# A change to a kernel

A Trainium2 kernel in raw Bass. Each change is traced through the code before it is run; then its result is given, and at the end why.

## The inputs

From the reference program:

~~~python
D_MODEL = 1024
BATCH = 1
SEQ = 128
DEPTH = 1
DEC_BATCH = 1
DEC_SEQ = 256
PAST_LEN = 128
GRID_W = 64
D_MIX = D_MODEL
D_RNN = D_MIX // 2
D_FOURIER = D_MIX - D_RNN
RNN_HEADS = 8
RNN_HEAD_DIM = D_RNN // RNN_HEADS
CONV_W = 4
CONV_LEFT = 2
RG_C = 8.0
FOURIER_GROUPS = 4
FOURIER_GROUP_DIM = D_FOURIER // FOURIER_GROUPS
D_IN = 2 * D_RNN + D_FOURIER
N_GROUPS = 4
EXPERTS_PER_GROUP = 4
N_EXPERTS = N_GROUPS * EXPERTS_PER_GROUP
TOP_K = 2
D_EXPERT = D_MODEL // 2
ALPHA = (2.0 * DEPTH) ** 0.25
BETA = (8.0 * DEPTH) ** -0.25
LN_EPS = 1e-5
N_MOD = 6
kernel_name = "hybrid_rglru_fnet_hmoe_flow_step"
~~~

The reference program's inputs, by name, type and shape:

~~~text
x_prompt: float32 [1, 128, 1024]
x_sample: float32 [1, 256, 1024]
state_rglru: float32 [1, 1, 2, 512]
c: float32 [1, 1024]
c_ctx: float32 [1024]
ln_in_g: float32 [1024]
ln_in_b: float32 [1024]
w_ada: float32 [1, 1024, 6144]
b_ada: float32 [1, 6144]
w_in: float32 [1, 1024, 1536]
conv_w: float32 [1, 4, 512]
conv_b: float32 [1, 512]
rg_wa: float32 [1, 2, 8, 64, 64]
rg_ba: float32 [1, 2, 512]
rg_wi: float32 [1, 2, 8, 64, 64]
rg_bi: float32 [1, 2, 512]
rg_lam: float32 [1, 2, 512]
fn_w: float32 [1, 4, 128, 128]
fn_b: float32 [1, 512]
w_out: float32 [1, 1024, 1024]
ln1_g: float32 [1, 1024]
ln1_b: float32 [1, 1024]
router_g_w: float32 [1, 1024, 4]
router_g_b: float32 [1, 4]
router_e_w: float32 [1, 1024, 16]
router_e_b: float32 [1, 16]
ex_w_gate: float32 [1, 16, 1024, 512]
ex_w_up: float32 [1, 16, 1024, 512]
ex_w_down: float32 [1, 16, 512, 1024]
ln2_g: float32 [1, 1024]
ln2_b: float32 [1, 1024]
~~~

## The kernel

This version passes the check below. Parts that the changes do not touch are left out, as marked.

~~~python
from contextlib import ExitStack
import numpy as np
import concourse.bass as bass
from concourse import mybir
F32 = mybir.dt.float32
F32R = mybir.dt.float32r
BF16 = mybir.dt.bfloat16
I32 = mybir.dt.int32
ALU = mybir.AluOpType
ACT = mybir.ActivationFunctionType
AX = mybir.AxisListType
P = 128
D = 1024
KD = D // P
# ... lines 15 to 17 left out
NT = TOK // P
# ... lines 19 to 21 left out
NE = 16
NG = 4
EPG = NE // NG
FE = D // 2
KF = FE // P
GRID_W = 64
ALPHA = 2.0 ** 0.25
LN_EPS = 1e-5
W = SEQ + 3 + LAT + 1
TC = [0, SEQ + 3, SEQ + 3 + P]
SEG = [(0, SEQ), (SEQ + 3, LAT)]
SEGC = [(0, SEQ), (SEQ, LAT)]
XW = W + 3
UNIT = 4096
RING = 6
SLOTS = 7
NP1 = 17
HALF = P // 2
CAP = P
PASSES = TOK // CAP
NSLOT = 2 * TOK
HS = NSLOT // 2
XCOL = NSLOT + CAP
# ... lines 45 to 51 stand in the diff
C_COD4 = C_COD16 + 16
C_SUM = C_COD4 + 4
C_ROW = C_SUM + NG + NE
C_SEG = C_ROW + 4
C_IOTA = C_SEG + 3 * NE
NCONST = C_IOTA + NSLOT
F_CH, F_CTX, F_LAT = 0, 256, 512
F_TRI = F_LAT + 2 * 512
NDFT = F_TRI + 2 * P
A_C, A_CTX, A_BADA, A_LNG, A_LNB, A_CW, A_CB, A_L1G, A_L1B, NA = 0, 8, 16, 64, 72, 80, 96, 100, 108, 116
B_BA, B_BI, B_LAM, B_ST, B_FB, NB = 0, 8, 16, 24, 32, 36
SH1, SC1, G1, SH2, SC2, G2 = range(6)
def constants():
    c = np.zeros((P, NCONST), np.float32)
    c[:, C_ID:C_ID + P] = np.eye(P)
    c[:, C_IOTA:C_IOTA + NSLOT] = np.arange(NSLOT)
    c[:, C_COD16:C_COD16 + NE] = NE - np.arange(NE)
    c[:, C_COD4:C_COD4 + NG] = NG - np.arange(NG)
    c[:, C_ROW] = np.arange(P) % HALF
    for pb in range(PASSES):
# ... lines 72 to 89 left out
    freqs = (1.0 / (10000.0 ** (np.arange(q, dtype=np.float32) / q))).astype(np.float32)
    k = np.arange(GRID_W, dtype=np.float32)[:, None] * freqs[None]
    pos = np.concatenate([np.sin(k), np.cos(k)], axis=-1).astype(np.float32)
    return c, f, pos
def build(nc, t):
    ctx = ExitStack()
    with ctx:
        def sem(name):
            return ctx.enter_context(nc.semaphore(name))
        def at(name, off, shape, dt=F32):
            return nc.alloc_sbuf_tensor_at(name, shape, dt, offset=off)
        base = (nc._sbuf_addr_for_side("left") + 31) // 32 * 32
        RB = UNIT * 4
        ring = [at(f"ring{s}", base + s * RB, [P, UNIT]) for s in range(RING)]
        o = base + RING * RB
        xn = at("xn", o, [P, NT, D])
        o += NT * D * 4
        place = [o]
        def keep(name, shape, dt=F32):
            n = int(np.prod(shape[1:])) * (2 if dt == BF16 else 4)
# ... lines 110 to 126 stand in the diff
        ab = at("ab", place[0] + 32, [P, 2])
        spl = keep("spl", [P, 6, 8])
        stat = keep("stat", [P, NT, 16])
        selq = keep("selq", [P, 4], F32R)
        stin = keep("stin", [P, 16])
        small = keep("small", [P, 8])
        pw = keep("pw", [P, 2, NT])
        wk = keep("wk", [P, 2, NT])
        comb = keep("comb", [P, NT, NE])
        totoff = keep("totoff", [P, 2, NE])
        io = keep("io", [P, 1 + PASSES, NE])
        cnt = keep("cnt", [P, 1 + NE + PASSES * NE], I32)
        rowid = keep("rowid", [P, 2, NT], I32)
        wr = keep("wr", [P, KD, 32])
        rb = keep("rb", [P, NG + NE])
        lg = keep("lg", [P, NT, NG + NE])
        router0 = place[0]
        rt = keep("rt", [P, 8, NT, NE])
        oh5 = at("oh5", router0, [P, NT, NG + NE])
        mark5 = at("mark5", router0 + 256, [P, NT, NG + NE])
        top5 = at("top5", router0 + 512, [P, 2, NT, 5])
        stq = at("stq", place[0], [P, 24])
        rs = keep("rs", [P, 12, NT])
        seltmp = at("seltmp", router0, [P, TOK])
        A0 = place[0]
        bg1 = at("bg1", A0 + 10240, [P, D])
        g1p = at("g1p", A0 + 14336, [P, 2, 512], F32R)
        lgT = at("lgT", A0, [P, TOK])
        tmp2 = at("tmp2", A0 + 10240, [P, 2, D])
        h2T = at("h2T", A0 + 18432, [P, KD, TOK])
        h2H = at("h2H", A0 + 30720, [P, NT, D], F32R)
        h2L = at("h2L", A0 + 43008, [P, NT, D], F32R)
        B0 = A0 + 39296
        rows0 = A0 + 55680
        end = rows0 + 8 * D * 4
        assert end <= base + nc.sbuf_bytes_remaining
        sel = at("sel", A0, [P, NT, NSLOT], F32R)
        Prow = at("Prow", A0 + 9216, [P, 2, TOK])
        selA = at("selA", A0 + 26624, [P, 2, HS])
        xTa = at("xTa", A0 + 12288, [P, KD // 2, XCOL])
        xTb = at("xTb", rows0, [P, KD // 2, XCOL])
        assert 12288 + KD // 2 * XCOL * 4 <= 26624 and KD // 2 * XCOL * 4 <= 16384
        xs = [at("xs0", A0 + 26624, [P, KD, CAP]), at("xs1", A0 + 30720, [P, KD, CAP])]
        sg = at("sg", A0 + 34816, [P, FE])
        hid = at("hid", A0 + 36864, [P, FE])
        hTs = at("hTs", A0 + 38912, [P, KF, CAP])
        selT = [at("selT0", A0 + 40960, [P, TOK], F32R), at("selT1", A0 + 70016, [P, TOK], F32R)]
        y12 = at("y12", A0 + 43008, [P, NT, D])
# ... lines 175 to 180 stand in the diff
        ring.append(at("ring6", rows0 + 4 * D * 4, [P, UNIT]))
        g2r = at("g2r", rows0 + 4 * D * 4, [P, 2, D])
        ln2 = at("ln2", rows0 + 6 * D * 4, [P, 2, D])
        hT = at("hT", B0, [P, KD, W])
        mixT = at("mixT", B0 + 6272, [P, CR, TOK])
        rtmp = at("rtmp", B0 + KD * W * 4, [P, 2, W])
        assert KD * W * 4 + 2 * W * 4 <= RB and 6272 + CR * TOK * 4 <= KD * W * 4 and B0 + RB == rows0
        o = B0 + RB
        gr = at("gr", o, [P, CR, W]); o += CR * W * 4
        xf = at("xf", o, [P, FG, W]); o += FG * W * 4
        Z = at("Z", o, [P, 2, NT, 2 * P]); o += 2 * NT * 2 * P * 4
        mixed = at("mixed", o, [P, FG, 2, P]); o += 2 * P * 4
        fnw = at("fnw", o, [P, FG, P]); o += FG * P * 4
        dft = at("dft", o, [P, NDFT]); o += NDFT * 4
        hfb = at("hfb", o, [P, 2, W]); o += 2 * W * 4
        assert o <= end
        rows = at("rows", rows0, [P, 4, D])
        o = A0
        gtmp = at("gtmp", o, [P, 3, 4, W])
        pos = at("pos", o, [P, NT, D // 2])
        o += max(3 * 4 * W * 4, 2 * D * 4)
        xc = at("xc", o, [P, CR, W]); o += CR * W * 4
        xpad = at("xpad", o, [P, CR, XW + 1]); o += CR * (XW + 1) * 4
        lnin = at("lnin", A0, [P, 2, D])
        yfs = at("yfs", o, [P, CR, TOK])
        wbd = at("wbd", o, [P, 16, P]); o += 16 * P * 4
        assert o <= B0, (o, B0)
        rowA = at("rowA", B0 + 2 * RB, [P, P])
        rowB = at("rowB", B0 + 2 * RB + P * 4, [P, P])
        PS = ctx.enter_context(nc.psum_tensor("PS", [P, 8, 512], F32))
        s = {n: sem(n) for n in (
            "const_in iota_in rowA_in rowB_in lnin_in wbd_in smallw_in ln1_in ln2_in rtr_in cols_ps "
            "cols_sb cond_done zeroed ln_xhat xT_ps xT_sb mrow_sb modT_ps mod_sb h_done win_ps win_sb "
            "conv_done gate_ps gate_act rec_v mult_done q_done ta_done sq_done scan_done gelu_t gelu_th "
            "gelu_done yr_done mixed_ps mixed_sb z_ps z_sb f_ps yf_sb g1p_done row_ps row_sb mix_ps x1n "
            "x1_done mod2_done xh_ps ev_act ev_dve h2b_ps x1T_sb x1b_ps h2hi h2lo h2T_sb bg1_in part_ps lgT_sb lg_ps assign_done gap_done rank_ps route_done "
            "pos_pool p1_used state_done st_ps st_row st_out tri_done dve_step act_step pool_step "
            "pw_done selA_done sel_done prow_ps prow_sb disp_ps disp_sb tail0 io_done comb_done "
            "unit_used xs_ready sg_done silu_done hid_done ht_ps hts_done yh_done yl_done selA2 selT_done "
# ... lines 220 to 226 stand in the diff
        ring_in = [sem(f"ring_in{k}") for k in range(SLOTS)]
        def unit3(buf, n=512):
            return buf[:, :].rearrange("p (k n) -> p k n", n=n)
        def need(eng, name, value):
            if isinstance(value, int) and value <= 0:
                return
            eng.wait_ge(s[name], value)
        def p1_loaded(eng, u):
# ... lines 235 to 241 stand in the diff
        wout = t["w_out"][0].rearrange("(k p) n -> p k n", p=P)
        p1_units = ([(ada, SH1 * D), (ada, SC1 * D), (win, 0), (ada, SH1 * D + 512), (ada, SC1 * D + 512)]
                    + [(win, 1024), (win, 512)]
                    + [(ada, G1 * D), (ada, G1 * D + 512), (ada, SH2 * D), (ada, SH2 * D + 512),
                       (wout, 0), (ada, G2 * D + 512), (ada, SC2 * D), (ada, SC2 * D + 512),
                       (wout, 512), (ada, G2 * D)])
        WIN_UNIT = [2, 5, 6]
        CONSUMED = [0, 1, 3, 4, 2, 7, 8, 5, 9, 10, 6, 13, 14, 11, 15, 16, 12]
        ISSUED = [0, 1, 2, 3, 4, 5, 6, 7, 9, 10, 8, 13, 14, 11, 15, 16, 12]
        WOUT_UNIT = [11, 15]
        PIECES = [[(0, 0, 512), (1, 512, 512)], [(2, 0, 512), (3, 512, 512)], [(4, 0, 512), (5, 512, 256), (1, 768, 256)]]
        def consumed(u):
            return CONSUMED.index(u) + 1
        GATE_WITHIN = {5: 1, 6: 3, 7: 4, 8: 6}
        GATE_AFTER = {4: 0, 5: 2, 7: 5, 8: 7}
        ADA = [(SH1, 0), (SC1, 0), (SH1, 1), (SC1, 1), (G1, 0), (G1, 1), (SH2, 0), (SH2, 1), (SC2, 0), (SC2, 1),
               (G2, 0), (G2, 1)]
        ADA_UNIT = [0, 1, 3, 4, 7, 8, 9, 10, 13, 14, 16, 12]
        GA, GB, GG1, GD, GE = range(5)
# ... lines 261 to 286 left out
        def used(eng, v):
            need(eng, "unit_used", v + 1)
        def tokens_of(eng, e):
            return eng.value_load(cnt[0:1, 1 + e:2 + e], min_val=0, max_val=TOK)
        def fork(eng, n, few, many):
            with eng.If(n > HALF):
# ... lines 293 to 297 left out
        def overflow(eng, most, body, before=None, after=None):
# ... lines 299 to 327 left out
        def _(sp):
            for i in range(NT):
                tokens = t["x_prompt"][0] if i == 0 else t["x_sample"][0, (i - 1) * P:i * P]
                sp.dma_start(xn[:, i, :], tokens).then_inc(x_in[i], 16)
                for h in range(2):
                    src = t["pos"][2 * (i - 1) + h].partition_broadcast(HALF) if i else t["pos"]
                    sp.dma_start(pos[HALF * h:HALF * (h + 1), i, :], src).then_inc(pos_in[i], 16)
            for u in ISSUED:
                src, c0 = p1_units[u]
                if u >= RING:
                    sp.wait_ge(s["p1_used"], consumed(u - RING))
                dst, k0 = unit3(ring[(u + 1) % RING]), 0
                if u in half_in:
                    k0 = KD // 2
                    sp.dma_start(dst[:, 0:k0, :], src[:, 0:k0, c0:c0 + 512]).then_inc(half_in[u], 16)
                sp.dma_start(dst[:, k0:, :], src[:, k0:, c0:c0 + 512]).then_inc(ring_in[(u + 1) % RING], 16)
                if u == 6:
                    sp.wait_ge(s["zeroed"], 1)
                    for gi, n in enumerate(("rg_wa", "rg_wi")):
# ... lines 347 to 351 left out
                if u == 8:
                    sp.dma_start(cst[:, C_IOTA:], t["const"][:, C_IOTA:]).then_inc(s["iota_in"], 16)
            for v, e, j in [order[v] for v in (2, 3, RING, 0, 4, 5, 1)] + order[SLOTS:]:
# ... lines 355 to 363 left out
                if v == 1:
                    sp.dma_start(slot_rows[:, :], t["empty"].partition_broadcast(EMPTY + 16)).then_inc(s["empty_in"], 16)
            sp.wait_ge(s["unit_used"], NU - SLOTS + 1)
            for r, n in enumerate(("ln2_g", "ln2_b")):
# ... lines 368 to 370 left out
            def again(k, pb, e):
                sp.wait_ge(s["ov_acc"], k * NT + 1)
                for j in range(3):
                    w = experts[j][:, bass.ds(e, 1)]
# ... lines 375 to 378 left out
            for i in range(NT):
                dst = t["y_prompt"][0] if i == 0 else t["y_sample"][0, (i - 1) * P:i * P]
                for n, (c0, w_) in enumerate(((0, D),) if i < NT - 1 else ((0, 512), (512, 512))):
                    sp.wait_ge(s["fin_done"], i + n + 1)
                    sp.dma_start(dst[:, c0:c0 + w_], y12[:, i, c0:c0 + w_]).then_inc(s["out_done"], 16)
            sp.wait_ge(s["out_done"], 16 * (NT + 1))
        @block.scalar
        def _(act):
            n_step = [0]
            def root(n):
                i = n % NT
                act.wait_ge(s["var_done"], n + 1)
                act.activation(stat[:, i, 13:14], stat[:, i, 13:14], ACT.Sqrt).then_inc(s["root_done"], 1)
# ... lines 392 to 396 left out
            act.dma_start(cst[:, 0:C_IOTA], t["const"][:, 0:C_IOTA]).then_inc(s["const_in"], 16)
            act.dma_start(rowB[0:NB, :], t["colsB"]).then_inc(s["rowB_in"], 16)
            def decay():
                act.wait_ge(s["cols_sb"], 1)
                for q, c0 in enumerate((A_CTX, A_C)):
# ... lines 402 to 406 left out
            def ada_rows(g):
# ... lines 408 to 412 left out
                act.copy(mrow[:, :], PS[:, SUM_BANK[g], :]).then_inc(s["mrow_sb"], 1)
            def x_cols(i):
                if i == 0:
                    act.wait_ge(s["zeroed"], 3)
                for hf in range(2):
                    act.wait_ge(s["xT_ps"], 2 * i + hf + 1)
                    act.copy(hT[:, 4 * hf:4 * hf + 4, TC[i]:TC[i] + P],
# ... lines 420 to 459 left out
            for w in range(12):
                if w == 10:
                    act.wait_ge(s["state_done"], 8)
                    for r, n in enumerate(("ln_in_g", "ln_in_b")):
# ... lines 464 to 467 left out
                if w == 4:
                    act.wait_ge(s["mixed_ps"], 1)
                    for h in range(2):
                        last = act.copy(mixed[:, :, h, :], PS[:, 6 + h, :].rearrange("p (g j) -> p g j", j=P))
# ... lines 472 to 481 left out
                src = PS[:, w % 4, 0:W]
                if w < 4:
                    act.copy(xpad[:, c, 2:2 + W], src).then_inc(s["win_sb"], 1)
                elif w < 8:
                    act.copy(xf[:, c, :], src).then_inc(s["win_sb"], 1)
                else:
                    act.copy(gr[:, c, :], src).then_inc(s["win_sb"], 1)
# ... lines 489 to 492 left out
                if w >= 8:
                    act.wait_ge(s["z_ps"], c + 1)
                    act.copy(Z[:, c % 2, 0:2, :], PS[:, 6, :].rearrange("p (i n) -> p i n", n=256))
                    act.copy(Z[:, c % 2, 2, :], PS[:, 7, 0:256]).then_inc(s["z_sb"], 1)
# ... lines 497 to 499 left out
            act.copy(tri_ones[:, :, :], dft[:, F_TRI:].rearrange("p (a n) -> p a n", n=P)).then_inc(s["tri_done"], 1)
            act.wait_ge(s["yr_done"], CR)
            for k, n in enumerate(("ln1_g", "ln1_b")):
# ... lines 503 to 515 left out
            def h2_high(i):
                act.wait_ge(s["h2b_ps"], i + 1)
                act.copy(by_chunk(h2H[:, i, :]), by_row(token_ps(i))).then_inc(s["h2hi"], 1)
# ... lines 519 to 534 left out
            act.copy(lgT[:, 0:2 * P], PS[:, 0, 0:2 * P]).then_inc(s["lgT_sb"], 1)
# ... lines 536 to 540 left out
            act.wait_ge(s["x1b_ps"], 1)
            act.copy(xn[:, NT - 1, :], PS[:, 4:6, :].rearrange("p a n -> p (a n)")).then_inc(s["x1_done"], 1)
            ada_rows(GE)
            def x_out(n):
                h, k = n // KD, n % KD
                act.wait_ge(s["disp_ps"], n + 1)
                dst = (xTa if k < KD // 2 else xTb)[:, k % (KD // 2), h * HS:(h + 1) * HS]
                act.copy(dst, PS[:, 4 + n % 4, 0:HS]).then_inc(s["disp_sb"], 1)
            act.wait_ge(s["x1n"], NT + 1)
            for n in range(2 * KD):
                if n == KD // 2:
                    act.wait_ge(s["prow_ps"], 1)
                    act.copy(Prow[:, :, :], PS[:, 0:2, 0:TOK]).then_inc(s["prow_sb"], 1)
                    act.wait_ge(s["x1_done"], NT)
                x_out(n)
                if n == KD + 1:
                    act.wait_ge(s["gap_done"], 1)
                    act.activation(mark5[:, :, 2 * NG:3 * NG], mark5[:, :, NG:2 * NG], ACT.Exp).then_inc(s["pos_pool"], 1)
                    act.activation(rs[:, 9, :], rs[:, 8, :], ACT.Exp).then_inc(s["pos_pool"], 1)
            act.wait_ge(s["route_done"], 1)
# ... lines 561 to 583 stand in the diff
                off = offs[e] = act.value_load(cnt[0:1, 1 + NE + e:2 + NE + e], min_val=0, max_val=NSLOT)
                dst = xs[e % 2]
                if e == 1:
                    act.wait_ge(s["disp_sb"], 2 * KD)
                    act.wait_ge(s["sel_done"], 2 * NT)
                    act.wait_ge(s["tail0"], 1)
                if e >= 3:
                    used(act, unit(e - 2, 1))
                def few():
                    act.copy(dst[:, 0:KD // 2, 0:HALF], xTa[:, :, bass.ds(off, HALF)])
                    act.copy(dst[:, KD // 2:, 0:HALF], xTb[:, :, bass.ds(off, HALF)]).then_inc(s["xs_ready"], 1)
                def many():
                    act.copy(dst[:, 0:KD // 2, :], xTa[:, :, bass.ds(off, CAP)])
                    act.copy(dst[:, KD // 2:, :], xTb[:, :, bass.ds(off, CAP)]).then_inc(s["xs_ready"], 1)
                fork(act, n, few, many)
            def gate_tanh(e):
                used(act, unit(e, 0))
                need(act, "hid_done", e)
                fork(act, counts[e],
                     lambda: act.activation(sg[:, 0:FE // 2], PS[:, gate_bank(e), 0:FE // 2], ACT.Tanh, scale=0.5)
                     .then_inc(s["sg_done"], 1),
                     lambda: act.activation(sg[:, :], PS[:, gate_bank(e), :], ACT.Tanh, scale=0.5).then_inc(s["sg_done"], 1))
            def hid_out(e):
                act.wait_ge(s["ht_ps"], e + 1)
                if e:
                    used(act, unit(e - 1, 2))
                fork(act, counts[e],
                     lambda: act.copy(hTs[:, 0:2, :], PS[:, turn_bank(e), 0:2 * P].rearrange("p (c n) -> p c n", n=P))
                     .then_inc(s["hts_done"], 1),
                     lambda: act.copy(hTs[:, :, :], PS[:, turn_bank(e), :].rearrange("p (c n) -> p c n", n=P))
                     .then_inc(s["hts_done"], 1))
# ... lines 615 to 621 stand in the diff
                fork(act, counts[e],
                     lambda: act.copy(dst[:, 0:512], PS[:, 3, :]).then_inc(s["yh_done"], 1),
                     lambda: act.copy(dst[:, :], PS[:, 3:5, :].rearrange("p a n -> p (a n)")).then_inc(s["yh_done"], 1))
            counts[0] = tokens_of(act, 0)
            offs[0] = act.value_load(cnt[0:1, 1 + NE:2 + NE], min_val=0, max_val=NSLOT)
            x_in(1)
            gate_tanh(0)
            def g2_copy(n):
                if n == 0:
                    used(act, unit(NE - 2, 0))
                act.wait_ge(s["g2_ps"], n + 1)
                act.copy(g2r[:, n // 2, (n % 2) * 512:(n % 2 + 1) * 512], PS[:, 7, :]).then_inc(s["g2_sb"], 1)
            most = most_of(act)
            for e in range(LAST - 1):
                gate_tanh(e + 1)
                if e == G2_AT:
                    g2_copy(0)
                hid_out(e)
                if e == G2_AT:
                    g2_copy(1)
# ... lines 642 to 644 left out
                (rows_out if e < BY_ROWS else y_out)(e)
# ... lines 646 to 651 left out
            def again(k, pb, e):
                off = act.value_load(cnt[0:1, bass.ds(pb * NE + e + 1 + NE, 1)], min_val=0, max_val=NSLOT)
                act.wait_ge(s["ov_acc"], k * NT + 1)
                act.copy(xs[0][:, 0:KD // 2, :], xTa[:, :, bass.ds(off, CAP)])
                act.copy(xs[0][:, KD // 2:, :], xTb[:, :, bass.ds(off, CAP)]).then_inc(s["ov_xs"], 1)
# ... lines 657 to 659 left out
                act.copy(hTs[:, :, :], PS[:, 2, :].rearrange("p (c n) -> p c n", n=P)).then_inc(s["ov_hts"], 1)
                act.wait_ge(s["ov_y"], k + 1)
                act.copy(yh[:, :], PS[:, 3:5, :].rearrange("p a n -> p (a n)")).then_inc(s["ov_yh"], 1)
# ... lines 663 to 666 left out
        def _(dve):
# ... lines 668 to 675 left out
            def norm_var(x, st):
# ... lines 677 to 679 left out
                dve.tensor_scalar(st[:, 13:14], st[:, 13:14], LN_EPS, None, ALU.add).then_inc(s["var_done"], 1)
            def norm_root(st):
                n_norm[0] += 1
                dve.wait_ge(s["root_done"], n_norm[0])
# ... lines 684 to 687 left out
            def silu_cond():
# ... lines 689 to 691 left out
                for q, c0 in enumerate((A_CTX, A_C)):
# ... lines 693 to 695 left out
                dve.tensor_copy(cond32[:, :, 6:8], cond[:, :, :]).then_inc(s["cond_done"], 1)
# ... lines 697 to 745 left out
            def modulate(hf):
# ... lines 747 to 757 left out
                for k in range(k0, k0 + 4):
                    for q, (c0, n) in enumerate(SEG):
# ... lines 760 to 779 left out
            for b in range(2):
# ... lines 781 to 790 left out
                for it in range(4 * b, 4 * b + 4):
                    c, d = it // 2, it % 2
                    for n, (c0, m) in enumerate(SEG):
# ... lines 794 to 812 left out
            link(dve.tensor_copy(g1p[:, 0, :], mrow[:, :]))
            dve.tensor_tensor(g1p[:, 1, :], mrow[:, :], g1p[:, 0, :].bitcast(F32), ALU.subtract).then_inc(s["g1p_done"], 1)
# ... lines 815 to 844 left out
            for i in range(NT):
                st, q = stat[:, i, :], (1 if i else 0)
                for n, (bank, c0, w_) in enumerate(PIECES[i]):
# ... lines 848 to 866 left out
                dve.tensor_scalar(st[:, 13:14], st[:, 13:14], LN_EPS, None, ALU.add).then_inc(s["var_done"], 1)
# ... lines 868 to 933 left out
            def pick(m):
                h, i = m // NT, m % NT
                need(dve, "sel_done", m - 1)
                dve.tensor_scalar(selA[:, m % 2, :], cst[:, C_IOTA + h * HS:C_IOTA + (h + 1) * HS], pw[:, 0, i:i + 1],
                                  None, ALU.is_equal).then_inc(s["selA_done"], 1)
            def pick2(m):
                h, i = m // NT, m % NT
                dve.wait_ge(s["selA_done"], m + 1)
                dve.scalar_tensor_tensor(out=sel[:, i, h * HS:(h + 1) * HS], in0=cst[:, C_IOTA + h * HS:C_IOTA + (h + 1) * HS],
# ... lines 943 to 967 left out
            for j, oh in enumerate((oh1, oh2)):
# ... lines 969 to 972 left out
            link(dve.tensor_scalar(inv, pw[:, :, :], totoff[:, 1, BY_ROWS:BY_ROWS + 1], None, ALU.is_ge))
# ... lines 974 to 976 left out
            dve.tensor_tensor(rowid[:, :, :], pw[:, :, :], inv, ALU.add).then_inc(s["rowid_done"], 1)
# ... lines 978 to 985 left out
            dve.tensor_copy(strow[0:8, :], PS[0:8, 1, 0:P]).then_inc(s["st_row"], 1)
# ... lines 987 to 991 left out
            link(dve.reciprocal(wk[:, 0, :], total))
            link(dve.tensor_tensor(wk[:, 1, :], wk[:, 0, :], ratio, ALU.mult))
            step(dve.tensor_tensor(rt[:, 6], oh1, wide(wk[:, 0, :], NE), ALU.mult))
            link(dve.tensor_tensor(rt[:, 7], oh2, wide(wk[:, 1, :], NE), ALU.mult))
            dve.tensor_tensor(comb[:, :, :], rt[:, 6], rt[:, 7], ALU.add).then_inc(s["comb_done"], 1)
# ... lines 997 to 1013 left out
            def hidden(e):
                used(dve, unit(e, 1))
                dve.wait_ge(s["silu_done"], e + 1)
                need(dve, "ht_ps", e)
                fork(dve, counts[e], lambda: hid_part(up_bank(e), 0).then_inc(s["hid_done"], 1),
                     lambda: (hid_part(up_bank(e), 0), hid_part(up_bank(e), 1).then_inc(s["hid_done"], 1)))
            def choose(e):
                if e == BY_ROWS:
                    dve.wait_ge(s["io_done"], 1 + PASSES)
                    dve.wait_ge(s["prow_sb"], 1)
                    dve.wait_ge(s["comb_done"], 1)
                    dve.wait_ge(s["disp_sb"], 2 * KD)
                n = e - BY_ROWS
                need(dve, "selT_done", n)
                need(dve, "c_ps", NT * (n - 1))
                def rows_of(q):
                    dve.tensor_scalar(seltmp[:, :], Prow[:, 0, :], io[:, q, e:e + 1], None, ALU.is_equal)\
                        .then_inc(s["selA2"], 1)
                    dve.wait_ge(s["selA2"], n + 1)
                    dve.scalar_tensor_tensor(out=selT[e % 2][:, :], in0=Prow[:, 1, :], scalar=io[:, q, e:e + 1],
                                             in1=seltmp[:, :], op0=ALU.is_equal, op1=ALU.add).then_inc(s["selT_done"], 1)
                fork(dve, counts[e], lambda: rows_of(0), lambda: rows_of(1))
            def y_low(e):
                dve.wait_ge(s["yh_done"], e - BY_ROWS + 1)
                high, low = y_parts(e)
                fork(dve, counts[e],
                     lambda: dve.tensor_tensor(low[:, 0:512], PS[:, 3, :], high[:, 0:512].bitcast(F32), ALU.subtract)
# ... lines 1041 to 1066 stand in the diff
            def slot_marks():
                dve.wait_ge(s["st_out"], 16)
                dve.wait_ge(s["modT_ps"], COL_COUNT[GE])
                link(dve.tensor_scalar(slotd[:, :, :], pw[:, :, :], totoff[:, 1, LAST:], None, ALU.subtract))
                number = cst[:, C_IOTA:C_IOTA + P]
                for i in range(NT):
                    link(dve.tensor_scalar(selt[:, i, :], number, slotd[:, 0, i:i + 1], None, ALU.is_equal))
                    dve.scalar_tensor_tensor(out=selt[:, i, :], in0=number, scalar=slotd[:, 1, i:i + 1], in1=selt[:, i, :],
                                             op0=ALU.is_equal, op1=ALU.add).then_inc(s["slot_done"], 1)
            def slot_copy():
                counts[LAST] = tokens_of(dve, LAST)
                dve.wait_ge(s["slot_ps"], 1)
                dve.tensor_copy(ab[:, :], PS[:, 7, 0:2]).then_inc(s["ab_sb"], 1)
            def slot_gates():
                dve.wait_ge(s["ab_sb"], 1)
                dve.wait_ge(s["g2_sb"], 4)
                used(dve, unit(LAST - 1, 1))
                def rows_of(n):
                    for h in range(2):
                        r = slice(n * h, n * (h + 1)) if n < P else slice(0, P)
# ... lines 1087 to 1090 left out
                        r = slice(n * h, n * (h + 1)) if n < P else slice(0, P)
                        out = g2x[r, 0:512] if n < P else g2x[:, 512 * h:512 * (h + 1)]
                        dve.wait_ge(s["g2x_part"], 2)
                        dve.scalar_tensor_tensor(out=out, in0=g2r[r, 0, 512 * h:512 * (h + 1)], scalar=ab[r, 1:2], in1=out,
                                                 op0=ALU.mult, op1=ALU.add).then_inc(s["g2x_done"], 1)
                fork(dve, counts[LAST], lambda: rows_of(HALF), lambda: rows_of(P))
            def scale_last():
                used(dve, unit(LAST, 2))
                dve.wait_ge(s["g2x_done"], 2)
                fork(dve, counts[LAST],
                     lambda: dve.tensor_tensor(gz[:, 0:512], PS[:, 3, :], g2x[:, 0:512], ALU.mult).then_inc(s["z_done"], 1),
                     lambda: dve.tensor_tensor(gz[:, :], PS[:, 3:5, :].rearrange("p a n -> p (a n)"), g2x[:, :], ALU.mult)
                     .then_inc(s["z_done"], 1))
            most = most_of(dve)
            silu(0)
            hidden(0)
            for e in range(LAST - 1):
                silu(e + 1)
                if e > BY_ROWS:
                    gather(e - 1, 0)
# ... lines 1111 to 1125 stand in the diff
            gather(LAST - 2, 0)
            slot_copy()
            gather(LAST - 2, 1)
            slot_gates()
            y_low(LAST - 1)
            gather(LAST - 2, 2)
            choose(LAST)
            silu(LAST)
            gather(LAST - 1, 0)
            gather(LAST - 1, 1)
            hidden(LAST)
            gather(LAST - 1, 2)
            dve.wait_ge(s["x1_done"], NT)
            settle(1)
            settle(2)
            scale_last()
            def from_ps():
                dve.wait_ge(s["c_ps"], NT * (NE - BY_ROWS))
                for i in range(NT):
                    dve.tensor_copy(halves(y12[:, i, :]), both(REST[i])).then_inc(s["ov_back"], 1)
                dve.wait_ge(s["ov_back"], NT)
                dve.nop().then_inc(s["ov_acc"], 1)
            def to_ps():
                for i in range(NT):
                    dve.tensor_copy(both(REST[i]), halves(y12[:, i, :])).then_inc(s["ov_back"], 1)
                dve.wait_ge(s["ov_back"], 2 * NT)
            def again(k, pb, e):
# ... lines 1153 to 1159 left out
                row = io[:, bass.ds(pb + 1, 1), bass.ds(e, 1)].rearrange("p a b -> p (a b)")
# ... lines 1161 to 1167 left out
                for i in range(NT):
                    dve.wait_ge(s["ov_c"], k * NT + i + 1)
                    dve.wait_ge(s["ov_acc"], k * NT + i + 1)
                    dve.scalar_tensor_tensor(out=gsum[:, :], in0=PS[:, 5:7, :].rearrange("p a n -> p (a n)"),
                                             scalar=comb[:, i, bass.ds(e, 1)], in1=g2r[:, 1 if i else 0, :],
                                             op0=ALU.mult, op1=ALU.mult).then_inc(s["ov_part"], 1)
                    dve.wait_ge(s["ov_part"], k * NT + i + 1)
                    dve.tensor_tensor(y12[:, i, :], y12[:, i, :], gsum[:, :], ALU.add).then_inc(s["ov_acc"], 1)
                dve.wait_ge(s["ov_acc"], k * NT + NT + 1)
            overflow(dve, most, again, from_ps, to_ps)
            def rest_var(i):
                st = stat[:, i, :]
                dve.wait_ge(s["c_ps"], NT * (LAST - BY_ROWS) + i + 1)
# ... lines 1181 to 1183 left out
                dve.tensor_scalar(st[:, 13:14], st[:, 13:14], LN_EPS, None, ALU.add).then_inc(s["var_done"], 1)
            def spread(i):
                st, m = stat[:, i, :], y12[:, i, :]
# ... lines 1187 to 1201 left out
        def _(pool):
# ... lines 1203 to 1208 left out
            pool.memset(cond32[:, :, :], 0.0).then_inc(s["zeroed"], 1)
# ... lines 1210 to 1228 left out
                pool.wait_ge(s["gelu_th"], c + 1)
                link(pool.tensor_scalar(tg, tg, 1.0, None, ALU.add))
                pool.tensor_tensor(g, g, tg, ALU.mult).then_inc(s["gelu_done"], 1)
            pool.dma_start(wr[:, :, 0:NG], t["router_g_w"][0].rearrange("(k p) n -> p k n", p=P)).then_inc(s["rtr_in"], 16)
            pool.dma_start(wr[:, :, NG:NG + NE], t["router_e_w"][0].rearrange("(k p) n -> p k n", p=P)).then_inc(s["rtr_in"], 16)
            pool.dma_start(rb[:, 0:NG], t["router_g_b"].partition_broadcast(P)).then_inc(s["rtr_in"], 16)
            pool.dma_start(rb[:, NG:], t["router_e_b"].partition_broadcast(P)).then_inc(s["rtr_in"], 16)
            pool.wait_ge(s["ln1_in"], 32)
            for i in range(NT - 1):
                pool.wait_ge(s["xh_ps"], 2 * i + 2)
                link(pool.tensor_tensor(xn[:, i, :], xn[:, i, :], rows[:, 2, :], ALU.mult))
                pool.tensor_tensor(xn[:, i, :], xn[:, i, :], rows[:, 3, :], ALU.add).then_inc(s["x1_done"], 1)
            pool.wait_ge(s["sel_done"], 2 * NT)
            pool.wait_ge(s["x1_done"], NT)
            pool.memset(xTa[:, :, NSLOT:], 0.0)
            pool.memset(xTb[:, :, NSLOT:], 0.0).then_inc(s["tail0"], 1)
            pool.wait_ge(s["st_row"], 1)
            pool.dma_start(t["new_state"], strow[0:2 * CR, :]).then_inc(s["st_out"], 16)
            pool.wait_ge(s["st_out"], 16)
# ... lines 1248 to 1259 stand in the diff
            pool.tensor_tensor(y12[:, 0, :], y12[:, 0, :], xn[:, 0, :], ALU.add).then_inc(s["pool_settled"], 1)
        @block.tensor
        def _(pe):
            ident = cst[:, C_ID:C_ID + P]
            pe.wait_ge(s["const_in"], 16)
            pe.wait_ge(s["rowA_in"], 16)
            pe.transpose(PS[:, 7, 0:NA], rowA[0:NA, :], cst[0:NA, C_ID:C_ID + NA])
            pe.wait_ge(s["rowB_in"], 16)
            pe.transpose(PS[:, 7, NA:NA + NB], rowB[0:NB, :], cst[0:NB, C_ID:C_ID + NB]).then_inc(s["cols_ps"], 1)
            def ada_sums(n, ks=range(KD)):
                g = next(i for i, m in enumerate(MEMBERS) if n in m)
                m = n - MEMBERS[g][0]
                last = n == MEMBERS[g][-1]
                u = ADA_UNIT[n]
                if u in half_in:
                    pe.wait_ge(half_in[u], 16)
                else:
                    p1_loaded(pe, u)
                w = unit3(ring[(ADA_UNIT[n] + 1) % RING])
# ... lines 1279 to 1287 left out
                for k in ks:
# ... lines 1289 to 1291 left out
                    mm = pe.matmul(PS[32 * j:32 * j + 32, SUM_BANK[g], :], cond32[:, k, 6 - 2 * m:38 - 2 * m], w[:, k, :],
# ... lines 1293 to 1295 left out
            def ada_cols(g):
# ... lines 1297 to 1299 left out
                for q in range(4):
                    mm = pe.matmul(PS[:, bank, p0 + 2 * n_m * q:p0 + 2 * n_m * (q + 1)], mrow[:, q * P:(q + 1) * P],
                                   cst[:, C_SUM:C_SUM + 2 * n_m], start=True, stop=True)
                mm.then_inc(s["modT_ps"], 1)
            def g1_row(q):
                pe.wait_ge(s["g1p_done"], 1)
                for h in range(2):
                    for part in range(2):
                        mm = pe.matmul(PS[:, 2 + 4 * q + h, :], selq[:, 2 * h + q:2 * h + q + 1].broadcast_to([P, P]),
                                       g1p[:, part, :], start=(part == 0), stop=(part == 1))
# ... lines 1310 to 1371 left out
            def pos_dft(g):
# ... lines 1373 to 1375 left out
                need(pe, "yf_sb", g)
# ... lines 1377 to 1429 left out
            for i in range(NT):
                for m, (bank, c0, nc_) in enumerate(PIECES[i]):
# ... lines 1432 to 1438 left out
                    for n, c in enumerate((4, 5, 6, 7, 0, 1, 2, 3)):
# ... lines 1440 to 1499 left out
            def dispatch(n, tiles=range(NT)):
# ... lines 1501 to 1503 left out
                for i in tiles:
# ... lines 1505 to 1507 left out
                    for part in (h2H, h2L):
                        mm = pe.matmul(PS[:, 4 + n % 4, 0:HS], part[:, i, k * P:(k + 1) * P],
                                       sel[:, i, h * HS:(h + 1) * HS], start=(i == 0 and part is h2H),
                                       stop=(i == NT - 1 and part is h2L))
# ... lines 1512 to 1536 left out
            def project_in(e, j, ks=range(KD)):
                v = unit(e, j)
                if j == 0:
                    need(pe, "silu_done", e)
# ... lines 1541 to 1548 left out
                else:
                    need(pe, "hid_done", e)
# ... lines 1551 to 1557 left out
                def few():
                    for k in ks:
                        for h in range(2):
                            mm = pe.matmul(PS[HALF * h:HALF * (h + 1), bank, 0:FE // 2], x(k, HALF),
# ... lines 1562 to 1570 left out
            def turn(e):
                pe.wait_ge(s["hid_done"], e + 1)
                need(pe, "hts_done", e)
# ... lines 1574 to 1580 left out
            def project_out(e):
                v = unit(e, 2)
                pe.wait_ge(s["hts_done"], e + 1)
                if e <= BY_ROWS:
                    need(pe, "row_sb2", e)
                else:
                    pe.wait_ge(s["yh_done"], e - BY_ROWS)
                    pe.wait_ge(s["yl_done"], e - BY_ROWS)
                loaded(pe, v)
                w = weights(v, D)
                def few():
                    for f in range(KF):
                        x = hTs[:, f % 2, HALF * (f // 2):HALF * (f // 2 + 1)]
                        for h in range(2):
                            mm = pe.matmul(PS[HALF * h:HALF * (h + 1), 3, :], x, w[:, f, h * 512:(h + 1) * 512],
# ... lines 1596 to 1604 left out
            def combine(e, i):
                n = e - BY_ROWS
# ... lines 1607 to 1610 left out
                if e < LAST - 2:
                    need(pe, "acc_done", NT * n + i)
                elif e < LAST and (e, i) != (LAST - 2, 0):
                    pe.wait_ge(s["acc_done"], NT * n + i - 1)
# ... lines 1615 to 1617 left out
                def few():
                    for q, part in enumerate(parts):
                        for h in range(2):
                            mm = pe.matmul(PS[:, banks[h], :], m[HALF * h:HALF * (h + 1), i * P:(i + 1) * P],
                                           part[HALF * h:HALF * (h + 1), 0:512], start=(q == 0), stop=(q == 1))
                    mm.then_inc(s["c_ps"], 1)
                def many():
                    for q, part in enumerate(parts):
                        for h in range(2):
                            mm = pe.matmul(PS[:, banks[h], :], m[:, i * P:(i + 1) * P], part[:, h * 512:(h + 1) * 512],
# ... lines 1628 to 1630 left out
            def combine_last(i):
                if i == 0:
                    pe.wait_ge(s["z_done"], 1)
                    pe.wait_ge(s["selT_done"], NE - BY_ROWS)
                m = selT[LAST % 2][:, i * P:(i + 1) * P].bitcast(F32)
                def few():
                    for h in range(2):
                        mm = pe.matmul(PS[:, REST[i][h], :], m[HALF * h:HALF * (h + 1), :], gz[HALF * h:HALF * (h + 1), 0:512],
# ... lines 1639 to 1645 left out
            def rest(i):
                if i == 0:
                    pe.wait_ge(s["pool_settled"], 1)
                    pe.wait_ge(s["acc_done"], NT * (LAST - 1 - BY_ROWS) + 2)
# ... lines 1650 to 1652 left out
                for h in range(2):
                    pe.matmul(PS[:, REST[i][h], :], ident, y12[:, i, 512 * h:512 * (h + 1)], start=True, stop=False)
            def slot_weights():
# ... lines 1656 to 1659 left out
                def tiles(n):
                    for h in range(P // n):
                        for q, of in enumerate(((1, 2), (0,))):
                            for i in of:
                                mm = pe.matmul(PS[n * h:n * (h + 1), 7, q:q + 1], selt[:, i, 0:n], comb[:, i, LAST:],
                                               start=(i == of[0]), stop=(i == of[-1]))
                    mm.then_inc(s["slot_ps"], 1)
                fork(pe, counts[LAST], lambda: tiles(HALF), lambda: tiles(P))
            def g2_row(n):
                need(pe, "g2_sb", n)
# ... lines 1670 to 1677 left out
            for e in range(LAST - 1):
                project_in(e + 1, 0)
                if e > BY_ROWS:
# ... lines 1681 to 1687 left out
                if e > BY_ROWS:
# ... lines 1689 to 1692 left out
                if e > BY_ROWS:
# ... lines 1694 to 1715 left out
            def again(k, pb, e):
# ... lines 1717 to 1736 left out
                for i in range(NT):
                    pe.wait_ge(s["ov_acc"], k * NT + i + 1)
                    for part in (yh, yl):
                        for h in range(2):
                            mm = pe.matmul(PS[:, 5 + h, :], selT[0][:, i * P:(i + 1) * P],
                                           part[:, h * 512:(h + 1) * 512], start=(part is yh), stop=(part is yl))
# ... lines 1743 to 1770 left out
~~~

## The check

Each version is built for the chip and then run in the instruction-level simulator with its race detector on. The run must end, and the outputs must be finite and agree with the reference within bounds. A version can fail by a data race, a semaphore race, a deadlock, NaN or inf, wrong values, a read of memory that it has not written, or a refusal by the build. The simulator fills memory that was never written with NaN and refuses most reads of bytes that still belong to an earlier tile.

## Change 1, to the kernel above

~~~diff
--- before.py
+++ after.py
@@ -45,7 +45,7 @@
 NU = 3 * NE
 LAST = NE - 1
 G2_AT = NE - 3
-BY_ROWS = 8
+BY_ROWS = 7
 EMPTY = NSLOT + CAP
 C_ID = 0
 C_COD16 = 128
@@ -110,17 +110,18 @@
             n = (n + 31) // 32 * 32
             place[0] += n
             return at(name, place[0] - n, shape, dt)
+        cst0 = place[0]
         cst = keep("cst", [P, NCONST])
         tri_ones = keep("tri_ones", [P, 2, P], BF16)
         marks16 = keep("marks16", [P, NT, NE], BF16)
         before16 = keep("before16", [P, NT, NE], BF16)
+        strow = at("strow", place[0], [P, P])
+        mrow = keep("mrow", [P, 512])
+        cond32 = keep("cond32", [P, KD, 38])
+        mod0 = place[0]
         modT = keep("modT", [P, 6 * KD, 2])
-        strow = at("strow", place[0], [P, P])
-        selt = at("selt", place[0], [P, NT, P])
-        mrow = keep("mrow", [P, 512])
         cols = keep("cols", [P, NA + NB])
         cond = keep("cond", [P, KD, 2])
-        cond32 = keep("cond32", [P, KD, 38])
         cmod = keep("cmod", [P, 2, KD, 2])
         bga = keep("bga", [P, 16])
         slotd = at("slotd", place[0], [P, 2, NT])
@@ -175,6 +176,10 @@
         yh = at("yh", A0, [P, D], F32R)
         yl = at("yl", A0 + 4096, [P, D], F32R)
         part = [at("part0", A0, [P, D]), at("part1", A0 + 4096, [P, D])]
+        stage0 = cst0 + (C_IOTA + P + 7) // 8 * 8 * 4
+        stage = at("stage", stage0, [P, D])
+        selt = at("selt", stage0 + D * 4, [P, NT, P])
+        assert stage0 + (D + NT * P) * 4 <= mod0
         gsum = at("gsum", A0 + 26624, [P, D])
         gz = at("gz", base, [P, D])
         g2x = at("g2x", base + D * 4, [P, D])
@@ -220,7 +225,7 @@
             "c_ps acc_done main_done ov_in ov_xs ov_g ov_u ov_sg ov_silu ov_hid ov_ht ov_hts ov_y ov_yh "
             "ov_yl ov_selA ov_sel ov_c ov_part ov_acc "
             "g2_ps g2_sb slot_done slot_ps ab_sb g2x_part g2x_done z_done pool_settled settle_done ov_back fin_done "
-            "out_done var_done root_done rowid_done empty_in row_sb2 row_out got_done sum_done").split()}
+            "out_done var_done root_done rowid_done empty_in row_sb2 row_out got_in sum_done").split()}
         pos_in = [sem(f"pos_in{i}") for i in range(NT)]
         half_in = {u: sem(f"half_in{u}") for u in (1, 2)}
         x_in = [sem(f"x_in{i}") for i in range(NT)]
@@ -235,7 +240,6 @@
             slot = (u + 1) % RING
             eng.wait_ge(ring_in[slot], 16 * ((u + 1) // RING + (slot > 0)))
         slot_rows = nc.dram_tensor("slot_rows", (EMPTY + 16, D), F32).ap()
-        got_in = [sem(f"got_in{i}") for i in range(NT)]
         block = ctx.enter_context(nc.Block())
         ada = t["w_ada"][0].rearrange("(k p) n -> p k n", p=P)
         win = t["w_in"][0].rearrange("(k p) n -> p k n", p=P)
@@ -561,23 +565,26 @@
             counts, offs = {}, {}
             def rows_out(e):
                 used(act, unit(e, 2))
-                need(act, "row_out", 32 * e)
+                need(act, "row_out", 32 * (e - 1))
+                dst = part[e % 2]
                 if e == 0:
                     act.wait_ge(s["disp_sb"], 2 * KD)
                     act.wait_ge(s["empty_in"], 16)
                 off = offs[e]
                 def few():
-                    act.copy(part[0][:, 0:512], PS[:, 3, :]).then_inc(s["row_sb2"], 1)
+                    act.copy(dst[:, 0:512], PS[:, 3, :]).then_inc(s["row_sb2"], 1)
                     act.wait_ge(s["row_sb2"], e + 1)
+                    need(act, "row_out", 32 * e)
                     for h in range(2):
                         act.dma_start(slot_rows[bass.ds(off, HALF), 512 * h:512 * (h + 1)],
-                                      part[0][HALF * h:HALF * (h + 1), 0:512]).then_inc(s["row_out"], 16)
+                                      dst[HALF * h:HALF * (h + 1), 0:512]).then_inc(s["row_out"], 16)
                 def many():
-                    act.copy(part[0][:, :], PS[:, 3:5, :].rearrange("p a n -> p (a n)")).then_inc(s["row_sb2"], 1)
+                    act.copy(dst[:, :], PS[:, 3:5, :].rearrange("p a n -> p (a n)")).then_inc(s["row_sb2"], 1)
                     act.wait_ge(s["row_sb2"], e + 1)
+                    need(act, "row_out", 32 * e)
                     for h in range(2):
                         act.dma_start(slot_rows[bass.ds(off, CAP), 512 * h:512 * (h + 1)],
-                                      part[0][:, 512 * h:512 * (h + 1)]).then_inc(s["row_out"], 16)
+                                      dst[:, 512 * h:512 * (h + 1)]).then_inc(s["row_out"], 16)
                 fork(act, counts[e], few, many)
             def x_in(e):
                 n = counts[e] = tokens_of(act, e)
@@ -615,7 +622,7 @@
             def y_out(e):
                 used(act, unit(e, 2))
                 if e == BY_ROWS:
-                    act.wait_ge(s["sum_done"], NT)
+                    act.wait_ge(s["row_out"], 32 * BY_ROWS)
                 need(act, "c_ps", NT * (e - BY_ROWS))
                 need(act, "yl_done", e - BY_ROWS)
                 dst = y_parts(e)[0]
@@ -1041,26 +1048,28 @@
                      .then_inc(s["yl_done"], 1),
                      lambda: dve.tensor_tensor(low[:, :], PS[:, 3:5, :].rearrange("p a n -> p (a n)"),
                                                high[:, :].bitcast(F32), ALU.subtract).then_inc(s["yl_done"], 1))
-            def row_sum(i):
-                dve.wait_ge(got_in[i], 32)
-                y = y12[:, i, :]
-                dve.tensor_scalar(y, y, wk[:, 0, i:i + 1], None, ALU.mult).then_inc(s["got_done"], 1)
-                dve.wait_ge(s["got_done"], i + 1)
-                dve.scalar_tensor_tensor(out=y, in0=part[i % 2][:, :], scalar=wk[:, 1, i:i + 1], in1=y,
+            def add_rows(e):
+                k = e - 1 - BY_ROWS
+                i, j = k // 2, k % 2
+                dve.wait_ge(s["got_in"], 16 * (k + 1))
+                dve.wait_ge(s["acc_done"], NT * k + i + 1)
+                dve.scalar_tensor_tensor(out=y12[:, i, :], in0=stage[:, :], scalar=wk[:, j, i:i + 1], in1=y12[:, i, :],
                                          op0=ALU.mult, op1=ALU.add).then_inc(s["sum_done"], 1)
             def gather(e, i):
                 n = e - BY_ROWS
                 dve.wait_ge(s["c_ps"], NT * n + i + 1)
                 src, y = both(c_banks(e, i)), halves(y12[:, i, :])
                 if n == 0:
-                    dve.wait_ge(s["sum_done"], i + 1)
+                    dve.tensor_scalar(y, src, comb[:, i, e:e + 1], None, ALU.mult).then_inc(s["acc_done"], 1)
                 else:
                     dve.wait_ge(s["acc_done"], NT * (n - 1) + i + 1)
-                dve.scalar_tensor_tensor(out=y, in0=src, scalar=comb[:, i, e:e + 1], in1=y,
-                                         op0=ALU.mult, op1=ALU.add).then_inc(s["acc_done"], 1)
+                    need(dve, "sum_done", min(n, 2 * NT))
+                    dve.scalar_tensor_tensor(out=y, in0=src, scalar=comb[:, i, e:e + 1], in1=y,
+                                             op0=ALU.mult, op1=ALU.add).then_inc(s["acc_done"], 1)
             def settle(i):
                 m = y12[:, i, :]
                 dve.wait_ge(s["acc_done"], NT * (LAST - 1 - BY_ROWS) + i + 1)
+                dve.wait_ge(s["sum_done"], 2 * NT)
                 link(dve.tensor_tensor(m, m, g2r[:, 1, :], ALU.mult))
                 dve.scalar_tensor_tensor(out=m, in0=xn[:, i, :], scalar=ALPHA, in1=m, op0=ALU.mult, op1=ALU.add)\
                     .then_inc(s["settle_done"], 1)
@@ -1111,15 +1120,13 @@
                 hidden(e + 1)
                 if e >= BY_ROWS:
                     choose(e)
-                if e == BY_ROWS:
-                    for i in range(NT):
-                        row_sum(i)
                 if e > BY_ROWS:
                     gather(e - 1, 1)
                 if e >= BY_ROWS:
                     y_low(e)
                 if e > BY_ROWS:
                     gather(e - 1, 2)
+                    add_rows(e)
                 if e == G2_AT - 2:
                     slot_marks()
             choose(LAST - 1)
@@ -1248,12 +1255,11 @@
             link(pool.tensor_scalar(xn[:, 0, :], xn[:, 0, :], ALPHA, None, ALU.mult))
             pool.wait_ge(s["rowid_done"], 1)
             pool.wait_ge(s["row_out"], 32 * BY_ROWS)
-            for i in range(NT):
-                for j, dst in enumerate((y12[:, i, :], part[i % 2][:, :])):
-                    if i == 2 and j == 1:
-                        pool.wait_ge(s["sum_done"], 1)
-                    pool.indirect_dma_start(dst, None, slot_rows, bass.IndirectOffsetOnAxis(ap=rowid[:, j, i:i + 1], axis=0))\
-                        .then_inc(got_in[i], 16)
+            for k in range(2 * NT):
+                need(pool, "sum_done", k)
+                pool.indirect_dma_start(stage[:, :], None, slot_rows,
+                                        bass.IndirectOffsetOnAxis(ap=rowid[:, k % 2, k // 2:k // 2 + 1], axis=0))\
+                    .then_inc(s["got_in"], 16)
             pool.wait_ge(s["g2_sb"], 4)
             pool.wait_ge(s["acc_done"], NT * (LAST - 1 - BY_ROWS) + 1)
             link(pool.tensor_tensor(y12[:, 0, :], y12[:, 0, :], g2r[:, 0, :], ALU.mult))
~~~

### Trace

1. Hunks in order.
 - `BY_ROWS` 8→7: experts 0..6 go through `slot_rows`, 7..14 through `combine`, 15 through `combine_last`.
 - SBUF order: `strow` over `mrow`, then `cond32`, then `mod0`, `modT`, `cols`.
 - New `stage` and `selt` lie over the tail of `cst` and what follows it.
 - Semaphore names: `got_done` goes and `got_in` becomes one semaphore in place of the per-tile list.
 - `rows_out`: buffer `part[e % 2]`, waits on `row_out`.
 - - `y_out`: its wait at `e == BY_ROWS` becomes `row_out` 32*7.
 - DVE: `row_sum` becomes `add_rows`; `gather` starts `y12` itself; `settle` gains a `sum_done` wait; the loop calls `add_rows(e)` for e > 7.
 - Pool: six gathers into `stage`, paced by `sum_done`.

2. Layout in bytes from `cst0`. C_COD4=144, C_SUM=148, C_ROW=168, C_SEG=172, C_IOTA=220, NCONST=988. `cst` is 3952, padded 3968. `tri_ones` ends at 4480, `marks16` at 4576, `before16` at 4672. `mrow` is 4672..6720, `cond32` 6720..7936, so `mod0`=7936. `stage0` is 352*4=1408; `stage` is 1408..5504, `selt` 5504..7040. The assertion holds: 7040 <= 7936. The kept tiles have only been permuted, so the total does not grow.

3. Does `stage` destroy a constant still needed? It begins at column 352. `slot_marks` reads `cst[:, C_IOTA:C_IOTA + P]`, columns 220..347, and the identity lies lower. Columns above 352 are read by `pick` and `pick2`; Pool has waited `sel_done` 2*NT before it reaches the gathers. Closed.

4. `tri_ones`, `marks16` and `before16` are ranking inputs by name; their readers are mostly left out. Pool waits `rowid_done`, raised after DVE has used `pw` and `totoff`, the ranking results. The printed lines show no later reader.

5. `strow` lies inside `stage` (4672..5184). Pool issues the `new_state` DMA and then executes `pool.wait_ge(s["st_out"], 16)` before any gather. Closed by that wait.

6. `mrow` is under both new tiles. Its last writer is ACT's `ada_rows(GE)`, before dispatch; PE's `ada_cols(GE)` placement is left out. `strow` already aliased the start of `mrow`, and Pool waits `st_row`, raised by the DVE write of `strow`; a legal `strow` write needs the readers of `mrow` columns 0..127 finished, and the readers of the further columns under `stage` are likely finished by then too. For `selt`, `slot_marks` waits `modT_ps` at `COL_COUNT[GE]`, which comes after the sums that read `cond32` and the columns that read `mrow`. Could `g2_row` read `mrow`? The old `selt` covered `mrow` columns 0..383 at e=11, and the g2 rows are copied at e=13, so live data there would already have been lost. Closed as far as the print allows.

7. `rows_out`, by hand.
 - e=0: waits `disp_sb` 16 and `empty_in`, copies to part0, issues two DMAs.
 - e=1: copies into part1 with no wait on DMA 0, then `need(act, "row_out", 32 * e)` = 32 before its DMAs.
 - e=2: waits 32*(2-1)=32, so part0 has been read by expert 0's DMAs.
 - e=6: waits 160, copies to part0, waits 192, issues; total 224.

 Could a later DMA's increments fill an earlier wait? The Trainium skill warns that two DMAs sharing one semaphore can do so. Here expert e's pair is issued only after 32*e has arrived in full, and each wait asks for whole pairs. The spill of one expert's 64 or 128 rows into the next one's slots is also ordered, since writes stay serial. Closed.

8. part1 is A0+4096..8192, inside `sel` (A0..9216). Its readers are dispatch matmuls; ACT waited `disp_sb` 2*KD at e=0, earlier on the same queue. `Prow` starts at A0+9216, clear of it.

9. `y_out(7)` waits `row_out` 224, so both parts have been read before `yh` is written. `yl` is written after `yh_done` 1, hence after that too. The removed `sum_done` wait protected part buffers as gather targets; `stage` takes that role. PE `project_out(7)` uses `need(pe, "row_sb2", 7)`, reached by seven copies; e=8 waits `yh_done` 1 and `yl_done` 1.

10. `choose(7)` writes `selT[1]` first, at A0+70016..71552. `xTb` ends at 55680+14336=70016, so they only touch. The region holds `rows[:, 3, :]`, read by Pool for x1; `choose` waits `disp_sb` 2*KD, which ACT raises after `x1_done` NT. `selT[0]` follows at e=8; `need(dve, "c_ps", NT * (n - 1))` covers reuse two experts later. `seltmp` overlays routing scratch and is behind `comb_done`. Closed.

11. First write of `y12`: `gather(7, i)` at e=8 is now a `tensor_scalar` from PSUM. That region was `h2L`, read in dispatch and covered by the same `disp_sb` wait. No read of unwritten `y12` remains, because n=0 assigns. The output is SBUF and the input one PSUM operand with a per-partition scalar, which is legal.

12. `add_rows` against the gathers.
 - e=8: k=0, i=0, j=0. Waits `got_in` 16 and `acc_done` 1; `gather(7,0..2)` have made it 3. `sum_done`→1.
 - e=9: `gather(8, i)`, n=1, waits `acc_done` i+1 and `sum_done` 1; `add_rows` k=1 waits `got_in` 32 and `acc_done` 4.
 - e=11: k=3, i=1, j=1, waits `got_in` 64 and `acc_done` 11 of 12.
 - e=13: k=5, i=2, j=1, waits `got_in` 96 and `acc_done` 18 of 18; `sum_done`→6.

 After the loop, n=6 and 7 wait min(n,6)=6. Every same-engine read-after-write on `y12` therefore has a wait. Six calls cover all (i,j) pairs once.

13. Pool issues gather k after `sum_done` k, so one gather at a time targets `stage`, and DVE has read the previous one. `got_in` 16*(k+1) has one possible source. `rowid[:, k % 2, k // 2]` matches `wk[:, j, i]`. Each gather writes all 128 by 1024 of `stage`. Source rows are behind `row_out` 224, whose first DMA was behind `empty_in`. Rows of experts 7 and above go by `inv` at `totoff[:, 1, 7]`; the remapping lines are left out and unchanged.

14. Is there a cycle? Gather 0 needs ACT's seven row experts, none of which needs `sum_done`. Of Pool's gathers, DVE at e=8 waits only for gather 0. Gather 5 needs `sum_done` 5 from e=12. Pool then goes to `g2_sb` and `acc_done` 22; DVE reaches 22 in `gather(14,0)` without Pool, since `pool_settled` is awaited only by PE's `rest`. PE's `combine` waits on `acc_done`, which counts 24. No cycle appears.

15. End accounting: combines give 8*3=24, `combine_last` makes 27; `from_ps` waits 3*9=27 and `rest_var` 25..27. `settle(i)` waits `acc_done` 22+i and `sum_done` 6. Pool's update of `y12[:, 0, :]` after `acc_done` 22 follows `add_rows` k=0,1, since `gather(14,0)` waited `sum_done` 6. `selT_done` reaches 9 = NE-7.

16. Weighing: every printed count closes. The riskiest new access is the gather into `stage` over `strow`, `mrow` and the ranking tiles, closed by `pool.wait_ge(s["st_out"], 16)`, the `st_row` wait and `rowid_done`. The residue is unseen readers of those tiles and unseen bank or buffer helpers tied to expert parity. The forecast is a pass.

Verdict before the run: it passes the check (chance of passing: 84 in 100).

### Result

The version passed the check.

## Why change 1 passed

A near version failed with a data race:

~~~text
RaceCondition: Single-core race (core 0)
WRITE(selt_104) without proper synchronization with prior op READ(selT1_111) which is PE instruction #1126, but this WRITE is only synchronized with PE instructions through #1107.
Prior Instruction I-5743 :  PE Matmult out=[dt.float32@PS_set+2560:[[4096, 128], [1, 512]]] in=[dt.float32r@yl_114_set:[[1024, 64], [1, 512]], dt.float32r@selT1_111_set:[[384, 64], [1, 128]]] start_tensor_calc=False stop_tensor_calc=True tile_size=(64, 128) tile_position=(0, 0) 
[cut]
~~~

From that version to this one:

~~~diff
--- before.py
+++ after.py
@@ -118,8 +118,9 @@
         strow = at("strow", place[0], [P, P])
         mrow = keep("mrow", [P, 512])
+        cond32 = keep("cond32", [P, KD, 38])
+        mod0 = place[0]
         modT = keep("modT", [P, 6 * KD, 2])
         cols = keep("cols", [P, NA + NB])
         cond = keep("cond", [P, KD, 2])
-        cond32 = keep("cond32", [P, KD, 38])
         cmod = keep("cmod", [P, 2, KD, 2])
         bga = keep("bga", [P, 16])
@@ -166,5 +167,4 @@
         xTa = at("xTa", A0 + 12288, [P, KD // 2, XCOL])
         xTb = at("xTb", rows0, [P, KD // 2, XCOL])
-        selt = at("selt", rows0 + KD // 2 * XCOL * 4, [P, NT, P])
         assert 12288 + KD // 2 * XCOL * 4 <= 26624 and KD // 2 * XCOL * 4 <= 16384
         xs = [at("xs0", A0 + 26624, [P, KD, CAP]), at("xs1", A0 + 30720, [P, KD, CAP])]
@@ -177,5 +177,8 @@
         yl = at("yl", A0 + 4096, [P, D], F32R)
         part = [at("part0", A0, [P, D]), at("part1", A0 + 4096, [P, D])]
-        stage = at("stage", cst0 + (C_IOTA + P + 31) // 8 * 8 * 4, [P, D])
+        stage0 = cst0 + (C_IOTA + P + 7) // 8 * 8 * 4
+        stage = at("stage", stage0, [P, D])
+        selt = at("selt", stage0 + D * 4, [P, NT, P])
+        assert stage0 + (D + NT * P) * 4 <= mod0
         gsum = at("gsum", A0 + 26624, [P, D])
         gz = at("gz", base, [P, D])
~~~

The tightest spot is `selt`, which `slot_marks` writes at e = 11 (G2_AT - 2) while other work still runs. From `cst0`, `stage` is 1408..5504 and `selt` 5504..7040. They only touch, so the gather that fills `stage` cannot hit `selt`, and `assert stage0 + (D + NT * P) * 4 <= mod0` (7040 <= 7936) keeps `modT` clear. `dve.wait_ge(s["modT_ps"], COL_COUNT[GE])` puts the writes behind the column matmuls of `ada_cols`, which read `mrow` and raise `modT_ps`; these use the rows copied from the sums that read `cond32`. The lines that set `COL_COUNT` are left out.

The near version put `selt` at `rows0 + KD // 2 * XCOL * 4`, which is A0+55680+14336 = A0+70016, exactly `selT1`. At e = 11 `choose(e)` has just filled `selT[1]` for expert 11. `slot_marks` then writes with no wait on PE's combine of expert 11; DVE has awaited `c_ps` only through expert 10. The message names that pair of tensors: WRITE(selt_104) against READ(selT1_111) by PE #1126, synchronized only through #1107. The read is likely expert 11's combine, tile 0.

The deciding rule, from the message: a write must be ordered after the last read of the same bytes. Before the change, `selt` stood over `strow` and `mrow`, apart from `selT1`. A chip run is not run.

The trace in hindsight. The forecast was right. Steps 2 and 6 decided it: the byte layout and the `modT_ps` wait. Step 6 is thin: old `selt` covered `mrow` columns 0..383, while new `selt` covers 208..511 and the first 320 bytes of `cond32`, so its argument from old coverage says nothing of columns 384..511. It also leans on left-out `ada_cols` placement and `g2_row` lines; step 4 leans on unseen readers of the ranking tiles, step 13 on unseen remapping lines. The result settles those doubts for the simulator only. Step 10 gave `selT1` as A0+70016..71552 and noted that `xTb` ends there, the very place the near version used.

To carry over. When a scratch tile is moved to a hand-computed address, add up the byte ranges of every tile at that address, including those that begin where a neighbour ends. Then check that the writer waits for the last earlier reader and writer of each one, live at that iteration or not.
